# A change to a kernel

A Trainium2 kernel in raw Bass. Each change is traced through the code before it is run; then its result is given, and at the end why.

## The inputs

From the reference program:

~~~python
D_MODEL = 1024
BATCH = 1
SEQ = 128
DEPTH = 1
DEC_BATCH = 1
DEC_SEQ = 512
PAST_LEN = 128
GRID_W = 64
N_HEADS_M = 8
HEAD_DIM_M = 128
D_MLSTM = N_HEADS_M * HEAD_DIM_M
CHUNK = 64
POOL_WINDOWS = (2, 4, 8, 16)
N_POOL_GROUPS = 4
POOL_GROUP_DIM = 128
D_POOL = N_POOL_GROUPS * POOL_GROUP_DIM
N_EXPERT_GROUPS = 4
EXPERTS_PER_GROUP = 4
N_EXPERTS = N_EXPERT_GROUPS * EXPERTS_PER_GROUP
D_EXPERT = 512
TOP_K_IN_GROUP = 2
IN_SPLITS = (D_MLSTM, D_MLSTM, D_MLSTM, D_MLSTM, 4 * N_HEADS_M, D_POOL, D_MODEL, D_MODEL)
D_IN = 4 * D_MLSTM + 4 * N_HEADS_M + D_POOL + 2 * D_MODEL
GATE_OFFSET = 4 * D_MLSTM
EPS = 1e-6
NEG = -1e30
kernel_name = "hybrid_mlstm_pool_hiermoe_diffusion_step"
~~~

The reference program's inputs, by name, type and shape:

~~~text
x_prompt: float32 [1, 128, 1024]
x_sample: float32 [1, 512, 1024]
state_C: float32 [1, 1, 2, 8, 128, 128]
state_n: float32 [1, 1, 2, 8, 128]
state_m: float32 [1, 1, 2, 8]
c: float32 [1, 1024]
c_ctx: float32 [1024]
w_mod: float32 [1, 1024, 6144]
b_mod: float32 [1, 6144]
g_norm1: float32 [1, 1024]
w_in: float32 [1, 1024, 6688]
b_in: float32 [1, 6688]
gn_gain: float32 [1, 1024]
w_pool_grp: float32 [1, 4, 128, 128]
pool_scale: float32 [1, 512]
w_proj_a: float32 [1, 1024, 1024]
w_proj_b: float32 [1, 512, 1024]
w_out: float32 [1, 1024, 1024]
g_norm2: float32 [1, 1024]
w_router_grp: float32 [1, 1024, 4]
b_router_grp: float32 [1, 4]
w_router_exp: float32 [1, 1024, 4, 4]
b_router_exp: float32 [1, 4, 4]
w_exp_gate: float32 [1, 16, 1024, 512]
w_exp_up: float32 [1, 16, 1024, 512]
w_exp_down: float32 [1, 16, 512, 1024]
g_final: float32 [1024]
~~~

## The kernel

This version passes the check below. Parts that the changes do not touch are left out, as marked.

~~~python
import concourse.bass as bass
from concourse import mybir
from contextlib import ExitStack
import numpy as np
F32 = mybir.dt.float32
F32R = mybir.dt.float32r
I32 = mybir.dt.int32
ALU = mybir.AluOpType
ACT = mybir.ActivationFunctionType
AX = mybir.AxisListType.X
P = 128
D = 1024
KT = D // P
TC, TL = 128, 512
T = TC + TL
NT = T // P
NL = TL // P
HALF = T // 2
H = 8
DH = 128
V1 = DH + 1
# ... lines 22 to 27 left out
CH = 2048
NRAW = 4
# ... lines 30 to 33 left out
N_YD = 5
# ... lines 35 to 41 left out
SCALE = DH ** -0.5
N_MOD1 = 8
N_QK, N_V, N_U = 8, 4, 2
N_MOD2 = 16
# ... lines 46 to 59 stand in the diff
C_WT = C_MF + 2
C_THR = C_WT + 4 * NT
C_EPS = C_THR + ROUNDS
C_END = C_EPS + 1
B_IN, B_MOD, G_1, G_2, G_F, G_N, P_S, W_END = 0, 52, 100, 108, 116, 124, 132, 136
class Steps:
    def __init__(self, eng, sem):
        self.eng, self.sem, self.base, self.n = eng, sem, 0, 0
    def on(self, ins):
        ins.then_inc(self.sem, 1)
        self.n += 1
    def wait(self):
        self.eng.wait_ge(self.sem, self.base + self.n)
    def do(self, ins):
        self.on(ins)
# ... lines 75 to 77 left out
def layer_kernel(nc, x_d, c_d, wst_d, wg_d, bg_d, col_d, wpool_d, wr_d, br_d, st_d, m0_d, cst_d,
                 rcnt_d, wexp_d, y_d, so_d, mo_d):
    ctx = ExitStack()
    with ctx:
        base = -(-nc.sbuf_base // 32) * 32
        ctx.enter_context(nc.sbuf_tensor("arena", [P, 207 * 256], F32))
        def at(name, kib, shape, dt=F32):
            return nc.alloc_sbuf_tensor_at(name, shape, dt, offset=base + int(kib * 1024))
        def sem(name):
            return ctx.enter_context(nc.semaphore(name))
        cst = at("cst", 0, [P, C_END])
        ident, ones = cst[:, C_ID:C_ID + P], cst[:, C_ONE:C_ONE + P]
        iota = cst[:, C_IOTA:C_IOTA + P]
        eps = cst[:, C_EPS:C_EPS + 1]
        col = at("col", 4.25, [P, W_END])
        mod = at("mod", 4.875, [P, 48, 2])
        gain = at("gain", 5.25, [P, KT, 2])
        cin = at("cin", 5.3125, [P, KT, 2])
        csil = at("csil", 5.375, [P, KT, 6])
# ... lines 97 to 102 left out
        hss = at("hss", 6.75, [P, NT, H])
# ... lines 104 to 111 left out
        raw = [at(f"raw{s}", 8 + 8 * s, [P, CH]) for s in range(NRAW)]
        whi = [at(f"whi{s}", 40 + 16 * s, [P, CH], F32R) for s in range(2)]
        wlo = [at(f"wlo{s}", 48 + 16 * s, [P, CH], F32R) for s in range(2)]
        hhi = at("hhi", 72, [P, KT, T], F32R)
        hlo = at("hlo", 92, [P, KT, T], F32R)
        hn = at("hn", 112, [P, KT, T])
# ... lines 118 to 123 stand in the diff
        mrow1 = at("mrow1", 92, [4, 8 * P])
        wgr = at("wgr", TMP, [P, KT, GP])
        wgh = at("wgh", TMP + 1.5, [P, KT, GP], F32R)
        wgl = at("wgl", TMP + 3, [P, KT, GP], F32R)
# ... lines 128 to 135 left out
        S = at("S", 51, [P, 20 * P])
        num = at("num", 61, [P, NT, 2, V1])
        qst = at("qst", TMP, [P, TL])
        kst = at("kst", TMP + 2.5, [P, T])
        stC = at("stC", TMP + 11.5, [P, 2, H, V1])
        kw = [[at(f"kw{p}{d}", o, [P, P]) for d, o in enumerate(((172.25, TMP + 2),
# ... lines 142 to 148 stand in the diff
        XP = [at(f"XP{i}", TMP + 2.5 * i, [P, GR, GW + 2 * PAD]) for i in range(2)]
        RP = [at(f"RP{i}", TMP + 5 + 3.75 * i, [P, 2 * GR - 1, GW]) for i in range(2)]
        rcnt = at("rcnt", TMP + 12.5, [P, NG, T])
        CP = [at(f"CP{i}", TMP + 22.5 + 0.625 * i, [P, TC + 2 * PAD]) for i in range(2)]
# ... lines 153 to 161 left out
        eraw = [at(f"eraw{s}", o, [P, CH]) for s, o in enumerate((72, 80, 88, 199.25))]
        ehi = [at(f"ehi{s}", 8 + 16 * s, [P, CH], F32R) for s in range(ESPL)]
        elo = [at(f"elo{s}", 16 + 16 * s, [P, CH], F32R) for s in range(ESPL)]
# ... lines 165 to 194 left out
        ps = ctx.enter_context(nc.psum_tensor("ps", [P, 8, 512], F32))
        def pair(e):
            return ps[:, 2 * (e % 4):2 * (e % 4) + 2, 0:HALF]
        def halves(ap):
            return ap.rearrange("p (a n) -> p a n", a=2)
        def f32(t):
            return t.bitcast(F32)
        d_const, d_st, d_pool, d_wp, d_xr = (sem(n) for n in (
            "d_const", "d_st", "d_pool", "d_wp", "d_xr"))
        d_x = [sem(f"d_x{k}") for k in range(KT // 2)]
        raw_full = [sem(f"raw_full{s}") for s in range(NRAW)]
        raw_free = [sem(f"raw_free{s}") for s in range(NRAW)]
        hi_ready = sem("hi_ready")
        blk_ready, blk_free = sem("blk_ready"), sem("blk_free")
        s_csil, s_sq, s_ssq, s_rstd, s_hn, s_hhi, s_hlo = (sem(n) for n in (
# ... lines 210 to 216 stand in the diff
        m_free, qc5_free, qc1_free, pv6_free, pv7_free = (sem(n) for n in (
            "m_free", "qc5_free", "qc1_free", "pv6_free", "pv7_free"))
        s_o, s_hd, s_yh, s_yl = (sem(n) for n in ("s_o", "s_hd", "s_yh", "s_yl"))
        s_pool, s_ybh, s_mg, s_mgh, s_mgl, s_xr = (sem(n) for n in (
            "s_pool", "s_ybh", "s_mg", "s_mgh", "s_mgl", "s_xr"))
        s_sq2, s_ssq2, s_rs2, s_h2, s_lg, s_ex, s_am, s_rk, s_tkp, s_tk, s_tkl, s_cnt = (sem(n) for n in (
            "s_sq2", "s_ssq2", "s_rs2", "s_h2", "s_lg", "s_ex", "s_am", "s_rk", "s_tkp", "s_tk",
            "s_tkl", "s_cnt"))
        e_full = [sem(f"e_full{s}") for s in range(ERAW)]
        e_free = [sem(f"e_free{s}") for s in range(ERAW)]
        e_hi, e_mm = sem("e_hi"), sem("e_mm")
        e_th, e_act, e_ws, e_sel, e_selp, e_selT, e_cmb, e_add, e_gat, e_aTp = (sem(n) for n in (
            "e_th", "e_act", "e_ws", "e_sel", "e_selp", "e_selT", "e_cmb", "e_add", "e_gat", "e_aTp"))
        e_xgh, e_xgl, e_aTh, e_aTl, e_yh, e_yl = (sem(n) for n in (
            "e_xgh", "e_xgl", "e_aTh", "e_aTl", "e_yh", "e_yl"))
        s_round = sem("s_round")
        s_wtr, s_hn2, s_sum, s_lgp, s_lgT, s_sumf, s_sum1 = (sem(n) for n in (
            "s_wtr", "s_hn2", "s_sum", "s_lgp", "s_lgT", "s_sumf", "s_sum1"))
        s_sqf, s_ssf, s_rsf, s_out = sem("s_sqf"), sem("s_ssf"), sem("s_rsf"), sem("s_out")
        s_yo, s_yp, s_yg, s_sto = (sem(n) for n in ("s_yo", "s_yp", "s_yg", "s_sto"))
        a_steps, v_steps, g_steps = sem("act_steps"), sem("dve_steps"), sem("pool_steps")
        v_head, v_item, a_head = sem("dve_head_steps"), sem("dve_item_steps"), sem("act_loop_steps")
# ... lines 239 to 246 left out
        def _(sp):
# ... lines 248 to 253 left out
            for s in range(NRAW):
                sp.sem_inc(raw_free[s], 1)
            for s in range(ERAW):
                sp.sem_inc(e_free[s], 1)
            def load_raw(i, s):
                sp.wait_ge(raw_free[s], i + 1)
                sp.dma_start(raw[s][:, :], wst_d[i * NRAW + s, :, :]).then_inc(raw_full[s], 16)
# ... lines 261 to 268 left out
            sp.wait_ge(blk_ready, E_OUT)
            for s in range(ERAW):
                if s == ERAW - 1:
                    sp.wait_ge(blk_ready, E_END)
# ... lines 273 to 282 left out
            first, last = list(range(N_YD)), list(range(N_YD, KT))
            order = sorted(first + last, key=lambda k: k * 3 if k < N_YD else (k - N_YD) * 5 + 4)
# ... lines 285 to 289 left out
                sp.dma_start(y_d[:, k, :], yout[:, k, :]).then_inc(s_out, 16)
            sp.wait_ge(s_out, 16 * KT)
            sp.wait_ge(s_sto, 32)
        @block.gpsimd
# ... lines 294 to 300 stand in the diff
                    gp.wait_ge(done[0], k + 1)
                    if k > 1:
                        gp.wait_ge(done[1], k - 1)
# ... lines 304 to 309 stand in the diff
            def pick_rows(h):
                for d in range(2):
                    row = cst[0:R16, bass.ds(h + (C_ID + d * H), 1)]
                    gp.tensor_tensor(pick[d][:, :], ones[0:R16, :], row.broadcast_to([R16, P]),
                                     ALU.mult).then_inc(s_pick, 1)
            pick_rows(0)
            with gp.Fori(1, H) as h:
                gp.wait_ge(s_m, h)
                pick_rows(h)
            gp.wait_ge(pv7_free, 1 + 3 * H)
# ... lines 320 to 323 left out
            gp.wait_ge(s_nm, 1 + H)
# ... lines 325 to 371 left out
            gp.sem_inc(s_pool, 1)
# ... lines 373 to 387 left out
        def _(act):
            act.sem_inc(blk_free, 4)
            st = Steps(act, a_steps)
            def split_hi(slot, use, p):
                act.wait_ge(raw_full[slot], (use + 1) * 16)
                act.activation(whi[p][:, :], raw[slot][:, :], ACT.Copy).then_inc(hi_ready, 1)
# ... lines 394 to 397 left out
            act.activation(csil[:, :, 2:4], cin[:, :, :], ACT.Tanh, scale=0.5).then_inc(s_csil, 1)
            act.activation(wgh[:, :, :], wgr[:, :, :], ACT.Copy).then_inc(s_wgh, 1)
# ... lines 400 to 403 left out
            def mod_row1(b):
                act.wait_ge(raw_free[NRAW - 1], b + 2)
                act.activation(mrow1[:, b * 512:(b + 1) * 512], ps[0:4, 2 + b, :], ACT.Copy)\
                   .then_inc(s_mrow, 1)
            mod_row1(0)
            act.wait_ge(s_ssq, 1)
            inv_rms(halves(rstd[:, :]), ps[:, 0:2, 0:HALF], D, s_rstd)
            split_hi(AT_QK % NRAW, AT_QK // NRAW, 0)
            mod_row1(1)
            for k in range(KT):
                act.wait_ge(s_hn, k + 1)
                act.activation(hhi[:, k, :], hn[:, k, :], ACT.Copy).then_inc(s_hhi, 1)
            act.wait_ge(s_gps, 1)
            act.activation(halves(gI[:, :]), ps[0:R16, 6:8, 0:HALF], ACT.Identity,
                           bias=bg[0:R16, :]).then_inc(s_gate, 1)
            act.activation(halves(gF[:, :]), ps[32:32 + R16, 6:8, 0:HALF], ACT.Identity,
                           bias=bg[32:32 + R16, :]).then_inc(s_gate, 1)
            act.wait_ge(s_lsg, 1)
            st.do(act.activation(gC[:, :], gC[:, :], ACT.Exp, scale=-1.0))
            act.activation(gC[:, :], gC[:, :], ACT.Ln, bias=cst[0:R16, C_ONE:C_ONE + 1])\
# ... lines 424 to 430 stand in the diff
                        act.activation(halves(QK[:, i * 8 + e, :]), pair(e), ACT.Identity,
                                       bias=col[:, bass.ds(i * 8 + e + B_IN, 1)])\
                           .then_inc(blk_free, 1)
            def v_rows(v, e):
                act.wait_ge(blk_ready, e + 1)
                st.on(act.activation(Vt[:, 0:3, v, 0:DH], ps[:, 2 * (e % 4), 0:3 * P].rearrange(
                    "p (t n) -> p t n", n=P), ACT.Copy))
                act.activation(Vt[:, 3:5, v, 0:DH], ps[:, 2 * (e % 4) + 1, 0:2 * P].rearrange(
                    "p (t n) -> p t n", n=P), ACT.Copy).then_inc(blk_free, 1)
            e = E_V
            for v in range(H):
                if v % 2 == 0:
                    c = AT_V + v // 2 + 1
                    split_hi(c % NRAW, c // NRAW, (v // 2 + 1) % 2)
                act.wait_ge(blk_ready, e + 1)
                act.activation(halves(vst[v % 2][:, :]), pair(e), ACT.Identity,
                               bias=col[:, 16 + v:17 + v]).then_inc(blk_free, 1)
# ... lines 448 to 453 left out
            act.wait_ge(blk_ready, E_G8 + 1)
# ... lines 455 to 460 left out
            act.activation(ws_tok[:, :], gps[:, 224:240], ACT.Exp).then_inc(blk_free, 1)
            act.wait_ge(blk_free, 4 + E_U)
            act.activation(ws_tok[:, :], ws_tok[:, :], ACT.Copy, scale=SCALE).then_inc(s_gtok, 1)
            for j in range(N_U):
# ... lines 465 to 467 left out
                for b in range(2):
                    e = E_U + 2 * j + b
                    act.wait_ge(blk_ready, e + 1)
                    act.activation(halves(U[:, 2 * j + b, :]), pair(e), ACT.Identity,
                                   bias=col[:, 24 + 2 * j + b:25 + 2 * j + b]).then_inc(blk_free, 1)
            act.wait_ge(s_gtok, 1)
            def scores_weights(i, hp, last=False):
# ... lines 475 to 478 left out
                def s_out(j):
# ... lines 480 to 482 left out
                    act.activation(S[:, o:o + n], ps[:, b, 0:n], ACT.Copy, scale=SCALE)\
                       .then_inc(s_sev, 1)
# ... lines 485 to 494 left out
                for d in range(2):
                    act.activation(kw[hp][d][:, :], ps[:, 4, 2 * P:3 * P], ACT.Copy,
                                   scale=ws_tok[:, bass.ds(h + d * H, 1)]).then_inc(s_kw, 1)
                for d in range(2):
                    act.activation(dg[d][:, :, :], dg[d][:, :, :], ACT.Exp).then_inc(s_exp, 1)
                if not last:
                    act.activation(kst[:, :], QK[:, h + (H + 1), :], ACT.Copy).then_inc(s_kst, 1)
            def final_state(i, hp):
                h = i * 2 + hp
# ... lines 504 to 527 stand in the diff
            act.wait_ge(s_nm, 1 + H)
            for j in range(N_O):
                c = AT_O + j + 1
                split_hi(c % NRAW, c // NRAW, (j + 1) % 2)
                for b in range(2):
                    e, f = E_O + 2 * j + b, 2 * j + b
                    act.wait_ge(blk_ready, e + 1)
                    act.activation(halves(O[:, f, :]), pair(e), ACT.Tanh, scale=0.5,
                                   bias=col[:, 28 + f:29 + f]).then_inc(blk_free, 1)
                if j == 1:
                    act.wait_ge(s_hd, 1)
                    inv_rms(hss[:, :, :], hss[:, :, :], DH, s_o)
            act.wait_ge(blk_free, 4 + E_TH)
            with act.Fori(0, N_G // NRAW) as i:
                for j in range(NRAW):
                    c = AT_G + j + 1
                    split_hi(c % NRAW, i + c // NRAW, (j + 1) % 2)
                    for b in range(2):
                        f = 2 * j + b
                        act.wait_ge(blk_ready, i * 8 + E_TH + f + 1)
                        act.activation(halves(TH[:, i * 8 + f, :]), pair(E_TH + f), ACT.Tanh,
                                       scale=0.5, bias=col[:, bass.ds(i * 8 + 36 + f, 1)])\
                           .then_inc(blk_free, 1)
            for g in range(NG):
                act.wait_ge(blk_ready, E_PL + g + 1)
                act.activation(halves(ybh[:, g, :]), pair(E_PL + g), ACT.Copy,
                               scale=col[:, P_S + g:P_S + g + 1]).then_inc(s_ybh, 1)
# ... lines 555 to 559 left out
            for j in range(N_A + N_OUT):
# ... lines 561 to 564 left out
                if j < 1 + N_A:
                    act.wait_ge(blk_ready, done[j])
                    split_hi(c % NRAW, c // NRAW, j % 2)
                for k in ks:
                    act.wait_ge(s_mg, k + 1)
                    act.activation(mgh[:, k, :], TH[:, k, :], ACT.Copy).then_inc(s_mgh, 1)
                if j >= 1 + N_A:
                    act.wait_ge(blk_ready, done[j])
# ... lines 573 to 584 left out
            for k in range(KT):
                act.wait_ge(s_hn2, k + 1)
                for c, a, b in ((0, 0, TC), (1, TC, T)):
                    ins = act.activation(h2[:, k, a:b], h2[:, k, a:b], ACT.Identity,
                                         bias=mod[:, 24 + k, c:c + 1], scale=gain[:, k, c:c + 1])
                ins.then_inc(s_h2, 1)
# ... lines 591 to 608 left out
            def tokens_hi(a, count):
                act.wait_ge(e_gat, count)
                act.activation(xgh[:, 4 * a:4 * a + 4, :].rearrange("p (b k) n -> p b (k n)", b=2),
                               ps[:, 4 + 2 * a:6 + 2 * a, :], ACT.Copy).then_inc(e_xgh, 1)
# ... lines 613 to 615 left out
            def act_hi(x, n):
                act.wait_ge(e_aTp, n * 2 + x + 1)
                act.activation(aTh[:, :, :].rearrange("p f n -> p (f n)"), ps[:, 0, :],
                               ACT.Copy).then_inc(e_aTh, 1)
            def out_hi(x, n):
                act.wait_ge(e_mm, n * ECH + 10 + 2 * x)
                act.wait_ge(e_ws, n + 1)
                act.activation(yh[:, x, :].rearrange("p (a n) -> p a n", a=2), ps[:, 2:4, :],
                               ACT.Copy, scale=wslot[:, x:x + 1]).then_inc(e_yh, 1)
# ... lines 625 to 660 left out
            inv_rms(halves(rs2[:, :]), ps[:, 0:2, 0:HALF], D, s_rsf)
        @block.vector
        def _(dve):
            st = Steps(dve, v_steps)
            def split_lo(slot, p, ci):
                dve.wait_ge(hi_ready, ci + 1)
                dve.tensor_tensor(wlo[p][:, :], raw[slot][:, :], f32(whi[p][:, :]), ALU.subtract)\
                   .then_inc(raw_free[slot], 1)
            def by(ap, shape):
                return ap.broadcast_to(shape)
            dve.sem_inc(m_free, 1)
            dve.sem_inc(s_nm, 1)
            dve.sem_inc(qc5_free, 1)
            dve.sem_inc(qc1_free, 1)
            dve.sem_inc(pv6_free, 1)
            dve.sem_inc(pv7_free, 1)
            dve.memset(csil[:, :, 0:2], 0.0).then_inc(s_csil, 1)
            dve.memset(csil[:, :, 4:6], 0.0).then_inc(s_csil, 1)
            dve.wait_ge(d_const, 16 * N_SMALL)
            dve.wait_ge(s_csil, 3)
            sl = csil[:, :, 2:4]
            st.do(dve.scalar_tensor_tensor(sl, sl, 1.0, cin[:, :, :], ALU.add, ALU.mult))
            dve.tensor_scalar(sl, sl, 0.5, None, ALU.mult).then_inc(s_csil, 1)
            st.on(dve.tensor_scalar(col[:, 28:52], col[:, 28:52], 0.5, None, ALU.mult))
            st.on(dve.tensor_scalar(half_gn[:, :], col[:, G_N:G_N + KT], 0.5, None, ALU.mult))
            dve.wait_ge(s_wgh, 1)
            dve.tensor_tensor(wgl[:, :, :], wgr[:, :, :], f32(wgh[:, :, :]), ALU.subtract)\
# ... lines 688 to 691 left out
            split_lo(AT_QK % NRAW, 0, 0)
            dve.wait_ge(s_modT, 1)
            rows = ps[:, 4, 0:32].rearrange("p (j c) -> p j c", c=2)
            st.do(dve.tensor_tensor(mod[:, 0:16, :], rows,
                                    by(col[:, B_MOD:B_MOD + 16].unsqueeze(2), [P, 16, 2]), ALU.add))
            st.do(dve.scalar_tensor_tensor(gain[:, :, :], mod[:, 8:16, :], 1.0,
                                           by(col[:, G_1:G_1 + KT].unsqueeze(2), [P, KT, 2]),
                                           ALU.add, ALU.mult))
            def input_lo(k):
                dve.wait_ge(s_hhi, k + 1)
                dve.tensor_tensor(hlo[:, k, :], hn[:, k, :], f32(hhi[:, k, :]), ALU.subtract)\
                   .then_inc(s_hlo, 1)
            for k in range(KT):
                for c, a, b in ((0, 0, TC), (1, TC, T)):
                    ins = dve.tensor_scalar(hn[:, k, a:b], hn[:, k, a:b], gain[:, k, c:c + 1],
                                            mod[:, k, c:c + 1], ALU.mult, ALU.add)
                ins.then_inc(s_hn, 1)
# ... lines 709 to 711 left out
            dve.wait_ge(s_gate, 2)
            st.on(dve.tensor_scalar(gB[:, :], gF[:, :], 0.0, None, ALU.min))
            dve.scalar_tensor_tensor(gC[:, :], gF[:, :], -1.0, gF[:, :], ALU.mult, ALU.max)\
               .then_inc(s_lsg, 1)
# ... lines 716 to 724 stand in the diff
            def scans(dst_f, dst_b, src, initial, op):
                for (a, b), ini in zip(segs, initial):
                    st.on(dve.tensor_tensor_scan(dst_f[:, a:b], gOne[:, a:b], src[:, a:b], ini,
                                                 ALU.mult, op))
# ... lines 729 to 735 left out
            dve.wait_ge(s_init, 1)
            scans(gA, gB, gF, (0.0, 0.0), ALU.add)
            pick(gF[:, :], gA[:, :], gB[:, :])
            split_lo((AT_V + 2) % NRAW, 0, CV + 2)
            st.do(dve.tensor_tensor(gA[:, :], gI[:, :], gF[:, :], ALU.subtract))
# ... lines 741 to 743 left out
            st.on(dve.scalar_tensor_tensor(gC[:, :], gF[:, :], -1.0, gB[:, :], ALU.mult, ALU.subtract))
# ... lines 745 to 756 left out
            def exponents(i, hp):
                h = i * 2 + hp
                dve.wait_ge(s_m, h + 1)
                for d in range(2):
                    neg = cst[:, (C_NEGF, C_NEGB)[d]:(C_NEGF, C_NEGB)[d] + P]
                    for t in range(NT):
                        src = ps[:, 4, d * P:(d + 1) * P] if t == 0 else \
                            ps[:, 2 + d, (t - 1) * P:t * P]
                        ins = dve.scalar_tensor_tensor(
                            DG[hp][d][:, t, :], src, a_tok[:, t, bass.ds(h + d * H, 1)], neg,
                            ALU.add, ALU.min)
                    ins.then_inc(s_tdg, 1)
            def products(i, hp):
                h, dg, off = i * 2 + hp, DG[hp], OFF[hp]
                dve.wait_ge(s_sev, h * 5 + 5)
                for d in range(2):
# ... lines 773 to 776 left out
                    ins = dve.tensor_tensor(diag, diag, S[:, :].rearrange(
                        "p (j x) -> p j x", x=TL + P)[:, 0:NL, 0:P], ALU.mult)
                    if d == 1:
                        ins.then_inc(m_free, 1)
                    dve.tensor_tensor(dg[d][:, 0, :], dg[d][:, 0, :], S[:, 2048:2048 + P], ALU.mult)
                    for j in (range(0, 3), range(1, 4))[d]:
                        o = (OFF_F, OFF_B)[d][j - d]
                        t0, n = ((j + 1) * P, (3 - j) * P) if d == 0 else (0, j * P)
                        ins = dve.tensor_tensor(off[d][:, o:o + n], off[d][:, o:o + n],
                                                S[:, j * TL + t0:j * TL + t0 + n], ALU.mult)
# ... lines 787 to 797 stand in the diff
                    "p (d n) -> p d n", n=V1)).then_inc(pv6_free, 1)
                for t in range(NL):
                    dve.wait_ge(s_pv, h * 6 + 2 + t)
                    qc, qs = ((5, qc5_free), (1, qc1_free))[t % 2]
# ... lines 802 to 808 stand in the diff
                                      ALU.add).then_inc(pf, 1)
            def outputs(i, hp, last=False):
                h = i * 2 + hp
# ... lines 812 to 815 left out
                em = em_tok[:, :, :].rearrange("p t (d h) -> p t d h", d=2)[:, :, :, bass.ds(h, 1)]
                den = num[:, :, :, DH:V1]
                rv = rinv[:, :, :].unsqueeze(3)
# ... lines 819 to 821 left out
                nn = num[:, :, :, 0:DH]
                hs.do(dve.tensor_tensor(nn, nn, by(rinv[:, :, :].unsqueeze(3), [P, NT, 2, DH]),
                                        ALU.mult))
                dve.wait_ge(s_pv, h * 6 + 6)
                dve.tensor_tensor(Vt[:, :, h, 0:DH], num[:, :, 0, 0:DH], num[:, :, 1, 0:DH],
# ... lines 827 to 848 left out
            dve.wait_ge(s_nm, 1 + H)
# ... lines 850 to 852 left out
            for t in range(NT):
                hv = Vt[:, t, :, 0:DH]
                st.do(dve.tensor_tensor(tmp, hv, hv, ALU.mult))
                ins = dve.tensor_reduce(hss[:, t, :], tmp, AX, ALU.add)
                if t < NT - 1:
                    st.do(ins)
                else:
                    ins.then_inc(s_hd, 1)
# ... lines 861 to 868 left out
            for k in range(KT):
                e = E_Y + k
                dve.wait_ge(blk_free, 4 + E_Y)
                dve.wait_ge(blk_ready, e + 1)
                st.on(dve.scalar_tensor_tensor(Y[:, k, 0:3 * P], O[:, k, 0:3 * P], 1.0,
                                               ps[:, 2 * (e % 4), 0:3 * P], ALU.add, ALU.mult))
                dve.scalar_tensor_tensor(Y[:, k, 3 * P:T], O[:, k, 3 * P:T], 1.0,
                                         ps[:, 2 * (e % 4) + 1, 0:2 * P], ALU.add, ALU.mult)\
                   .then_inc(blk_free, 1)
# ... lines 878 to 880 left out
            for g in range(NG):
                dve.wait_ge(s_ybh, g + 1)
                dve.scalar_tensor_tensor(halves(ybl[:, g, :]), pair(E_PL + g),
                                         col[:, P_S + g:P_S + g + 1], halves(f32(ybh[:, g, :])),
                                         ALU.mult, ALU.subtract).then_inc(blk_free, 1)
            split_lo((AT_B + 1) % NRAW, 1, CB + 1)
            for k in range(KT):
                dve.wait_ge(s_yh, k + 1)
                dve.scalar_tensor_tensor(hlo[:, k, :], Y[:, k, :], half_gn[:, k:k + 1],
                                         f32(hhi[:, k, :]), ALU.mult, ALU.subtract).then_inc(s_yl, 1)
                e = E_B + k
                dve.wait_ge(blk_ready, e + 1)
                dve.scalar_tensor_tensor(halves(TH[:, k, :]), halves(TH[:, k, :]), 1.0, pair(e),
                                         ALU.add, ALU.mult).then_inc(blk_free, 1)
# ... lines 895 to 899 left out
            for k in range(KT):
                e = E_A + k
                dve.wait_ge(blk_free, 4 + E_B + k + 1)
                dve.wait_ge(blk_ready, e + 1)
                dve.scalar_tensor_tensor(halves(TH[:, KT + k, :]), halves(TH[:, KT + k, :]), 1.0,
                                         pair(e), ALU.add, ALU.mult).then_inc(blk_free, 1)
                dve.wait_ge(blk_free, 4 + e + 1)
                dve.tensor_tensor(TH[:, k, :], TH[:, k, :], TH[:, KT + k, :], ALU.add)\
                   .then_inc(s_mg, 1)
                if k % 2 == 1:
# ... lines 910 to 912 left out
                    for kk in (k - 1, k):
                        dve.wait_ge(s_mgh, kk + 1)
                        dve.tensor_tensor(mgl[:, kk, :], TH[:, kk, :], f32(mgh[:, kk, :]),
                                          ALU.subtract).then_inc(s_mgl, 1)
# ... lines 917 to 920 left out
            for k in range(KT):
                e = E_OUT + k
                dve.wait_ge(blk_ready, e + 1)
# ... lines 924 to 930 left out
                dve.sem_inc(blk_free, 1)
                dve.sem_inc(s_xr, 1)
# ... lines 933 to 948 left out
            def token_lo(t):
                dve.wait_ge(s_tk, t + 1)
                dve.tensor_tensor(tkl[:, t, :].rearrange("p (a n) -> p a n", a=2),
                                  ps[:, 4 + 2 * (t % 2):6 + 2 * (t % 2), :],
                                  f32(tkh[:, t, :]).rearrange("p (a n) -> p a n", a=2),
                                  ALU.subtract).then_inc(s_tkl, 1)
# ... lines 955 to 977 left out
            dve.tensor_tensor(t4[:, :, :], gl, over(gm, EG), ALU.subtract).then_inc(s_ex, 1)
# ... lines 979 to 989 left out
            dve.tensor_tensor(ed, v2, v1, ALU.subtract).then_inc(s_ex, 1)
# ... lines 991 to 1001 left out
            dve.sem_inc(s_am, 1)
# ... lines 1003 to 1055 left out
            def act_lo(x, n):
                dve.wait_ge(e_aTh, n * 2 + x + 1)
                dve.tensor_tensor(aTl[:, :, :].rearrange("p f n -> p (f n)"), ps[:, 0, :],
                                  f32(aTh[:, :, :]).rearrange("p f n -> p (f n)"),
                                  ALU.subtract).then_inc(e_aTl, 1)
            def out_lo(x, n):
                dve.wait_ge(e_yh, n * 2 + 3 + x)
                dve.wait_ge(e_ws, n + 1)
                dve.scalar_tensor_tensor(yl[:, x, :].rearrange("p (a n) -> p a n", a=2),
                                         ps[:, 2:4, :], wslot[:, x:x + 1],
                                         f32(yh[:, x, :]).rearrange("p (a n) -> p a n", a=2),
                                         ALU.mult, ALU.subtract).then_inc(e_yl, 1)
# ... lines 1068 to 1117 left out
        def _(pe):
            def mm(out, lhsT, rhs, start, stop):
                return nc.tensor.matmul(out, lhsT, rhs, start=start, stop=stop)
# ... lines 1121 to 1128 left out
            def block_out(e, wh, wl, kt, at_w, rh, rl, ready=None):
                groups = [(pair(e)[:, a, :], cut_half(a)) for a in range(2)]
                for k in range(kt):
                    if ready is not None:
                        pe.wait_ge(ready, k + 1)
                    o = at_w + k * P
                    last = three(groups, wh[:, o:o + P], wl[:, o:o + P], rh[:, k, :], rl[:, k, :],
                                 k == 0, k == kt - 1)
                return last
            def chunk_split(slot, use):
                pe.wait_ge(raw_free[slot], use + 2)
            def dense(c, p, e0, i=0, rh=hhi, rl=hlo, kt=KT, per_i=0, ready=None):
                chunk_split(c % NRAW, i + c // NRAW)
                for b in range(CH // (kt * P)):
                    pe.wait_ge(blk_free, i * per_i + e0 + b + 1)
                    block_out(e0 + b, whi[p], wlo[p], kt, b * kt * P, rh, rl,
                              ready if b == 0 else None).then_inc(blk_ready, 1)
            def mod_chunk(slot, use, out, c2):
                pe.wait_ge(raw_full[slot], (use + 1) * 16)
                for k in range(KT):
                    last = mm(out, csil[:, k, 2 - 2 * c2:6 - 2 * c2],
                              raw[slot][:, k * 2 * P:(k + 1) * 2 * P],
                              k == 0 and c2 == 0, k == KT - 1 and c2 == 1)
                last.then_inc(raw_free[slot], 1)
            def square_sums(sq, summed, done):
                pe.wait_ge(summed, KT - 1)
                for a in range(2):
                    last = mm(ps[:, a, 0:HALF], ones, sq[:, 0, a * HALF:(a + 1) * HALF], True, True)
# ... lines 1157 to 1159 left out
            for c in range(N_MOD1):
                q = c // 2
                mod_chunk(c % NRAW, c // NRAW, ps[0:4, 2 + q // 2, (q % 2) * 2 * P:
# ... lines 1163 to 1165 left out
            for b in range(8):
                pe.wait_ge(s_mrow, b // 4 + 1)
                last = nc.tensor.transpose(ps[:, 4, 4 * b:4 * b + 4], mrow1[:, b * P:(b + 1) * P],
                                           ident[0:4, 0:4])
            last.then_inc(s_modT, 1)
            pe.wait_ge(s_wgl, 1)
            for k in range(KT):
                pe.wait_ge(s_hlo, k + 1)
                last = three([(ps[0:GP, 6 + a, 0:HALF], cut_half(a)) for a in range(2)],
                             wgh[:, k, :], wgl[:, k, :], hhi[:, k, :], hlo[:, k, :],
# ... lines 1176 to 1184 stand in the diff
                for t in range(NT):
                    last = nc.tensor.transpose(
                        ps[:, 2 * (e % 4) + t // 3, (t % 3) * P:(t % 3 + 1) * P],
                        vst[v % 2][:, t * P:(t + 1) * P], ident)
                last.then_inc(blk_ready, 1)
            e = E_V
            for v in range(H):
                c, p = AT_V + v // 2, (v // 2) % 2
                if v % 2 == 0:
                    chunk_split(c % NRAW, c // NRAW)
                pe.wait_ge(blk_free, e + 1)
                block_out(e, whi[p], wlo[p], KT, (v % 2) * KT * P, hhi, hlo).then_inc(blk_ready, 1)
                e += 1
                if v:
                    v_rows(v - 1, e)
                    e += 1
            v_rows(H - 1, e)
            pe.wait_ge(s_grow, 1)
            pe.wait_ge(blk_free, E_G8 + 1)
            g0 = 2 * (E_G8 % 4)
            for t in range(NT):
                for src, o in ((gA, 0), (gI, 64), (gC, 144)):
                    if t or src is not gI:
                        nc.tensor.transpose(ps[:, g0, o + t * R16:o + (t + 1) * R16],
                                            src[:, t * P:(t + 1) * P], ident[0:R16, 0:R16])
            nc.tensor.transpose(ps[:, g0, 224:240], gF[:, 0:P], ident[0:R16, 0:R16])\
              .then_inc(blk_ready, 1)
            for j in range(N_U):
                dense(AT_U + j, j % 2, E_U + 2 * j)
# ... lines 1214 to 1226 stand in the diff
                pe.wait_ge(s_pick, h * 2 + 2)
                pe.wait_ge(m_free, h + 1)
                for d in range(2):
                    mm(ps[:, 2 + d, :], pick[d][:, :], negM[:, TC:T], True, True)
                for d in range(2):
                    mm(ps[:, 4, d * P:(d + 1) * P], pick[d][:, :], negM[:, 0:TC], True, True)
# ... lines 1233 to 1246 stand in the diff
                       True, True).then_inc(s_sc, 1)
            def values(i, hp, last=False):
                h = i * 2 + hp
                def pv(t, bank, free):
                    pe.wait_ge(*free)
                    for d in range(2):
                        tiles = [t] if t == 0 else (range(1, t + 1), range(t, NT))[d]
                        for s in tiles:
                            if s == t:
                                w = DG[hp][d][:, t, :]
                            elif d == 0:
                                o = OFF_F[s - 1] + (t - s - 1) * P
                                w = OFF[hp][0][:, o:o + P]
                            else:
                                o = OFF_B[s - 2] + (t - 1) * P
                                w = OFF[hp][1][:, o:o + P]
# ... lines 1263 to 1270 stand in the diff
                if not last:
# ... lines 1272 to 1278 stand in the diff
                       qst[:, t * P:(t + 1) * P], stC[:, :, h, :], True, True)
                    pv(t + 1, (7, 6)[t % 2],
                       (pv7_free, h * 3 + 1 + t // 2) if t % 2 == 0
                       else (pv6_free, h * 3 + 2 + t // 2))
                pe.wait_ge(s_kw, h * 2 + 2)
                pe.wait_ge(pv7_free, h * 3 + 3)
                for d in range(2):
# ... lines 1286 to 1312 stand in the diff
            for k in range(H):
                e = E_Y + k
                pe.wait_ge(s_hd, 1 + NT)
                pe.wait_ge(blk_free, e + 1)
                for t in range(NT):
                    last = nc.tensor.transpose(
                        ps[:, 2 * (e % 4) + t // 3, (t % 3) * P:(t % 3 + 1) * P],
                        Vt[:, t, k, 0:DH], ident)
                last.then_inc(blk_ready, 1)
            with pe.Fori(0, N_G // NRAW) as i:
                for j in range(NRAW):
                    dense(AT_G + j, j % 2, E_TH + 2 * j, i, per_i=8)
            pe.wait_ge(s_pool, 1)
            pe.wait_ge(d_wp, 16)
            for g in range(NG):
                e = E_PL + g
                pe.wait_ge(blk_free, e + 1)
                for a in range(2):
                    last = mm(pair(e)[:, a, :], wpool[:, g, :], U[:, g, a * HALF:(a + 1) * HALF],
                              True, True)
                last.then_inc(blk_ready, 1)
            pe.wait_ge(blk_free, 4 + E_B)
# ... lines 1335 to 1342 left out
            pe.wait_ge(blk_free, 4 + E_END)
# ... lines 1344 to 1370 left out
            mm(out, ones, cum[:, :, :], False, True).then_inc(s_rk, 1)
# ... lines 1372 to 1481 left out
def _constants():
# ... lines 1483 to 1495 left out
    cnt = np.zeros((NG, T), np.float32)
    def width(n, w):
        i = np.arange(n)
        return np.clip(i - w // 2 + w, 0, n) - np.clip(i - w // 2, 0, n)
    for g, w in enumerate(WIN):
        cnt[g, :TC] = width(TC, w)
        cnt[g, TC:] = np.outer(width(GR, w), width(GW, w)).ravel()
    return c, np.ascontiguousarray(np.broadcast_to(1 / cnt, (P, NG, T)), dtype=np.float32)
def _layout(i):
    i = {k: np.asarray(v) for k, v in i.items()}
    fm = lambda a: a.T.reshape(KT, P, -1).transpose(1, 0, 2)
    cols = lambda v: v.reshape(-1, P).T
    def chunks(w, kt):
        nb, per = w.shape[1] // P, CH // (kt * P)
        return w.reshape(kt, P, nb, P).transpose(2, 1, 0, 3).reshape(
            nb // per, per, P, kt * P).transpose(0, 2, 1, 3).reshape(nb // per, P, CH)
    w, b = i["w_in"][0], i["b_in"][0]
    g0 = 4 * D
# ... lines 1514 to 1521 stand in the diff
    bg = np.zeros((GP, 1), np.float32)
    for dst, src in ((0, 0), (8, 16), (32, 8), (40, 24)):
        wg[:, :, dst:dst + H] = w[:, g0 + src:g0 + src + H].reshape(KT, P, H).transpose(1, 0, 2)
        bg[dst:dst + H, 0] = b[g0 + src:g0 + src + H]
    col = np.concatenate([cols(b[qkvu]), cols(b[late]), cols(i["b_mod"][0]), cols(i["g_norm1"][0]),
                          cols(i["g_norm2"][0]), cols(i["g_final"]), cols(i["gn_gain"][0]),
                          cols(i["pool_scale"][0])], axis=1)
    wr = np.concatenate([i["w_router_grp"][0], i["w_router_exp"][0].reshape(D, NE)], 1)
    br = np.concatenate([i["b_router_grp"][0], i["b_router_exp"][0].reshape(NE)])
    st = np.concatenate([i["state_C"][0, 0], i["state_n"][0, 0][..., None]], -1)
    up = lambda a: a.reshape(NPAIR, 2, 2, 4, P, DE).transpose(0, 1, 2, 4, 3, 5).reshape(
        NPAIR, 2, 2, P, CH)
    down = i["w_exp_down"][0].reshape(NPAIR, 4, 2, P, D).transpose(0, 1, 3, 2, 4).reshape(
        NPAIR, 4, P, CH)
    gu = np.stack([up(i["w_exp_gate"][0]), up(i["w_exp_up"][0])], 2).reshape(NPAIR, 8, P, CH)
    ex = np.concatenate([gu, down], 1)
    cst, rcnt = _constants()
    return dict(
        x=fm(np.concatenate([i["x_prompt"][0], i["x_sample"][0]])),
# ... lines 1541 to 1565 left out
~~~

## The check

Each version is built for the chip and then run in the instruction-level simulator with its race detector on. The run must end, and the outputs must be finite and agree with the reference within bounds. A version can fail by a data race, a semaphore race, a deadlock, NaN or inf, wrong values, a read of memory that it has not written, or a refusal by the build. The simulator fills memory that was never written with NaN and refuses most reads of bytes that still belong to an earlier tile.

## Change 1, to the kernel above

~~~diff
--- before.py
+++ after.py
@@ -46,14 +46,16 @@
 N_O, N_G, N_B, N_A, N_OUT = 4, 8, 2, 4, 4
 N_DENSE = N_MOD1 + N_QK + N_V + N_U + N_MOD2 + N_O + N_G + N_B + N_A + N_OUT
 AT_QK = N_MOD1
-AT_V = AT_QK + N_QK
+QSTEP = 3
+AT_V = AT_QK + QSTEP * N_QK
 AT_U = AT_V + N_V
-AT_MOD2 = AT_U + N_U
-AT_O = AT_MOD2 + N_MOD2
+AT_O = AT_U + N_U
 AT_G = AT_O + N_O
 AT_B = AT_G + N_G
 AT_A = AT_B + N_B
 AT_OUT = AT_A + N_A
+def mod_chunk_at(k):
+    return AT_QK + QSTEP * (k // 2) + 1 + k % 2
 C_ID, C_ONE, C_FWD, C_BWD, C_STRICT, C_IOTA, C_NEGF, C_NEGB = (P * i for i in range(8))
 C_MF = 8 * P
 C_MB = C_MF + 1
@@ -118,6 +120,7 @@
         xT = at("xT", 132, [P, KT, T])
         rstd = at("rstd", 172.5, [P, T])
         QK = at("QK", 112, [P, 2 * H, T])
+        macc = at("macc", 152, [P, 2, CH])
         Vt = at("Vt", 152, [P, NT, H, V1])
         U = at("U", 172.75, [P, NG, T])
         TMP = 182.75
@@ -142,7 +145,6 @@
                                                                  (202.3125, 202.8125))[p])]
               for p in range(2)]
         pick = [at("pick0", 71.25, [R16, P]), at("pick1", 193.75, [R16, P])]
-        mrow = at("mrow", 203.3125, [4, 2 * P])
         O = at("O", 132, [P, KT, T])
         Y = at("Y", 112, [P, KT, T])
         TH = at("TH", 132, [P, 2 * KT, T])
@@ -210,7 +212,8 @@
             "s_csil", "s_sq", "s_ssq", "s_rstd", "s_hn", "s_hhi", "s_hlo"))
         s_wgh, s_wgl, s_gps, s_gate, s_lsg, s_grow, s_gtok = (sem(n) for n in (
             "s_wgh", "s_wgl", "s_gps", "s_gate", "s_lsg", "s_grow", "s_gtok"))
-        s_init, s_mrow, s_modT = sem("s_init"), sem("s_mrow"), sem("s_modT")
+        s_init, s_mrow, s_modT, s_macc, s_mod2 = (sem(n) for n in (
+            "s_init", "s_mrow", "s_modT", "s_macc", "s_mod2"))
         s_pick, s_qst, s_kst, s_m, s_kw, s_sc, s_sev, s_tdg, s_exp, s_p, s_pv, s_nm = (
             sem(n) for n in ("s_pick", "s_qst", "s_kst", "s_m", "s_kw", "s_sc", "s_sev", "s_tdg",
                              "s_exp", "s_p", "s_pv", "s_nm"))
@@ -294,7 +297,6 @@
         def _(gp):
             st = Steps(gp, g_steps)
             gp.memset(gOne[:, :], 1.0).then_inc(s_init, 1)
-            gp.memset(Vt[:, :, :, DH:V1], 1.0).then_inc(s_init, 1)
             def sum_squares(sq, done, n=KT):
                 gp.wait_ge(done[0], 1)
                 for k in range(1, n):
@@ -304,6 +306,8 @@
                     gp.tensor_tensor(sq[:, 0, :], sq[:, 0, :], sq[:, k, :], ALU.add)\
                       .then_inc(done[1], 1)
             sum_squares(hn, (s_sq, s_sum1))
+            gp.wait_ge(s_modT, 1 + N_QK // NRAW)
+            gp.memset(Vt[:, :, :, DH:V1], 1.0).then_inc(s_init, 1)
             gp.wait_ge(s_gtok, 1)
             gp.dma_start(stC[:, :, :, :], st_d).then_inc(d_st, 16)
             gp.wait_ge(blk_ready, E_O)
@@ -424,7 +428,8 @@
                .then_inc(s_gate, 1)
             with act.Fori(0, N_QK // NRAW) as i:
                 for j in range(NRAW):
-                    split_hi((j + 1) % NRAW, i + AT_QK // NRAW + (j + 1) // NRAW, (j + 1) % 2)
+                    c = AT_QK + QSTEP * (j + 1)
+                    split_hi(c % NRAW, i * QSTEP + c // NRAW, (j + 1) % 2)
                     for b in range(2):
                         e = 2 * j + b
                         act.wait_ge(blk_ready, i * 8 + e + 1)
@@ -504,24 +509,16 @@
                 act.wait_ge(s_pv, h * 6 + 6)
                 act.activation(stC[:, :, h, :], ps[:, 7, 0:2 * V1].rearrange(
                     "p (d n) -> p d n", n=V1), ACT.Copy).then_inc(pv7_free, 1)
-            def mod_row(i, hp):
-                c1 = AT_MOD2 + 2 * hp + 1
-                act.wait_ge(raw_free[c1 % NRAW], i + c1 // NRAW + 2)
-                act.activation(mrow[:, :], ps[0:4, 0, 0:2 * P], ACT.Copy).then_inc(s_mrow, 1)
             act.activation(kst[:, :], QK[:, H, :], ACT.Copy).then_inc(s_kst, 1)
             scores_weights(0, 0)
-            mod_row(0, 0)
             with act.Fori(0, H // 2 - 1) as i:
                 scores_weights(i, 1)
                 final_state(i, 0)
-                mod_row(i, 1)
                 scores_weights(i + 1, 0)
                 final_state(i, 1)
-                mod_row(i + 1, 0)
             i = H // 2 - 1
             scores_weights(i, 1, last=True)
             final_state(i, 0)
-            mod_row(i, 1)
             act.wait_ge(s_p, H)
             split_hi(AT_O % NRAW, AT_O // NRAW, 0)
             final_state(i, 1)
@@ -716,9 +713,37 @@
             dve.wait_ge(s_gate, 3)
             st.wait()
             st.do(dve.tensor_tensor(gF[:, :], gB[:, :], gC[:, :], ALU.subtract))
+            def mod_sum(c, k, i):
+                slot, use = c % NRAW, i * QSTEP + c // NRAW
+                dve.wait_ge(raw_full[slot], (use + 1) * 16)
+                for q in range(2):
+                    ck = csil[:, k, 2 + q:3 + q]
+                    if k == 0:
+                        ins = dve.tensor_scalar(macc[:, q, :], raw[slot][:, :], ck, None, ALU.mult)
+                    else:
+                        if q == 0:
+                            dve.wait_ge(s_macc, i * KT + k)
+                        else:
+                            before = mod_chunk_at(k - 1)
+                            dve.wait_ge(raw_free[before % NRAW], i * QSTEP + before // NRAW + 2)
+                        ins = dve.scalar_tensor_tensor(macc[:, q, :], raw[slot][:, :], ck,
+                                                       macc[:, q, :], ALU.mult, ALU.add)
+                    ins.then_inc(s_macc if q == 0 else raw_free[slot], 1)
             with dve.Fori(0, N_QK // NRAW) as i:
                 for j in range(NRAW):
-                    split_lo((j + 1) % NRAW, (j + 1) % 2, i * 4 + j + 1)
+                    c = AT_QK + QSTEP * (j + 1)
+                    dve.wait_ge(hi_ready, i * 4 + j + 2)
+                    dve.tensor_tensor(wlo[(j + 1) % 2][:, :], raw[c % NRAW][:, :],
+                                      f32(whi[(j + 1) % 2][:, :]), ALU.subtract)\
+                       .then_inc(raw_free[c % NRAW], 1)
+                    for k in (2 * j, 2 * j + 1):
+                        mod_sum(mod_chunk_at(k), k, i)
+                dve.wait_ge(s_modT, i + 2)
+                dve.tensor_tensor(mod[:, bass.ds(i * 16 + 16, 16), :],
+                                  ps[:, 6, HALF:HALF + 32].rearrange("p (j c) -> p j c", c=2),
+                                  by(col[:, bass.ds(i * 16 + B_MOD + 16, 16)].unsqueeze(2),
+                                     [P, 16, 2]), ALU.add).then_inc(s_mod2, 1)
+                dve.wait_ge(s_mod2, i + 1)
             split_lo((AT_V + 1) % NRAW, 1, CV + 1)
             mf, mb = cst[0:R16, C_MF:C_MF + 1], cst[0:R16, C_MB:C_MB + 1]
             segs = ((0, TC), (TC, T))
@@ -787,11 +812,6 @@
                 ins.then_inc(s_p, 1)
             def numerators(i, hp):
                 h = i * 2 + hp
-                dve.wait_ge(s_modT, h + 2)
-                dve.tensor_tensor(mod[:, bass.ds(h * 4 + 16, 4), :],
-                                  ps[:, 5, 0:8].rearrange("p (j c) -> p j c", c=2),
-                                  by(col[:, bass.ds(h * 4 + B_MOD + 16, 4)].unsqueeze(2),
-                                     [P, 4, 2]), ALU.add).then_inc(qc5_free, 1)
                 dve.wait_ge(s_nm, h + 1)
                 dve.wait_ge(s_pv, h * 6 + 1)
                 dve.tensor_copy(num[:, 0, :, :], ps[:, 6, 0:2 * V1].rearrange(
@@ -802,7 +822,7 @@
                     wi = wi_tok[:, t + 1, :].rearrange("p (d h) -> p d h", d=2)[:, :, bass.ds(h, 1)]
                     dve.tensor_tensor(num[:, t + 1, :, :], ps[:, qc, 0:2 * V1].rearrange(
                         "p (d n) -> p d n", n=V1), by(wi, [P, 2, V1]), ALU.mult).then_inc(qs, 1)
-                    dve.wait_ge(qs, (h * 3 + 3 if qc == 5 else h * 2 + 2) + t // 2)
+                    dve.wait_ge(qs, h * 2 + 2 + t // 2)
                     pb, pf = ((7, pv7_free), (6, pv6_free))[t % 2]
                     dve.tensor_tensor(num[:, t + 1, :, :], num[:, t + 1, :, :],
                                       ps[:, pb, 0:2 * V1].rearrange("p (d n) -> p d n", n=V1),
@@ -1176,9 +1196,26 @@
                              k == 0, k == KT - 1)
             last.then_inc(s_gps, 1)
             pe.wait_ge(s_gate, 2)
+            def mod_columns(i):
+                for q in range(2):
+                    for b in range(16):
+                        o = HALF + 2 * b + q
+                        last = mm(ps[:, 6, o:o + 1], macc[:, q, b * P:(b + 1) * P], ones[:, 0:1],
+                                  True, True)
+                last.then_inc(s_modT, 1)
             with pe.Fori(0, N_QK // NRAW) as i:
                 for j in range(NRAW):
-                    dense(AT_QK + j, j % 2, 2 * j, i, per_i=8)
+                    c = AT_QK + QSTEP * j
+                    pe.wait_ge(raw_free[c % NRAW], i * QSTEP + c // NRAW + 2)
+                    for b in range(2):
+                        e = 2 * j + b
+                        pe.wait_ge(blk_free, i * 8 + e + 1)
+                        block_out(e, whi[j % 2], wlo[j % 2], KT, b * KT * P, hhi, hlo)\
+                            .then_inc(blk_ready, 1)
+                c = mod_chunk_at(KT - 1)
+                pe.wait_ge(s_macc, i * KT + KT)
+                pe.wait_ge(raw_free[c % NRAW], i * QSTEP + c // NRAW + 2)
+                mod_columns(i)
             def v_rows(v, e):
                 pe.wait_ge(blk_free, 4 + E_V + max(2 * v - 1, 0) + 1)
                 pe.wait_ge(blk_free, e + 1)
@@ -1214,13 +1251,6 @@
             pe.wait_ge(blk_free, 4 + E_O)
             pe.wait_ge(d_st, 16)
             pe.wait_ge(s_init, 2)
-            def mod_columns(h):
-                pe.wait_ge(s_mrow, h + 3)
-                pe.wait_ge(qc5_free, h * 3 + 1)
-                for b in range(2):
-                    ins = mm(ps[:, 5, 4 * b:4 * b + 4], mrow[:, b * P:(b + 1) * P], ident[0:4, 0:4],
-                             True, True)
-                ins.then_inc(s_modT, 1)
             def scores(i, hp):
                 h = i * 2 + hp
                 first = isinstance(h, int) and h == 0
@@ -1233,14 +1263,11 @@
                 pe.wait_ge(s_kst, h + 1)
                 nc.tensor.transpose(ps[:, 4, 2 * P:3 * P], kst[:, 0:P], ident).then_inc(s_m, 1)
                 if not first:
-                    pe.wait_ge(s_mrow, h + 2)
                     pe.wait_ge(s_sev, h * 5)
                 mm(ps[:, 0, 0:P], kst[:, 0:P], QK[:, h, 0:P], True, True).then_inc(s_sc, 1)
                 if not first:
                     pe.wait_ge(qc1_free, h * 2 - 1)
                 for j in range(NL):
-                    if j == 2 and not first:
-                        mod_columns(h - 1)
                     if j:
                         pe.wait_ge(s_sev, h * 5 + j)
                     mm(ps[:, (j + 1) % 2, :], kst[:, (j + 1) * P:(j + 2) * P], QK[:, h, TC:T],
@@ -1263,8 +1290,6 @@
                             ins = mm(ps[:, bank, d * V1:(d + 1) * V1], w, Vt[:, s, h, :],
                                      s == tiles[0], s == tiles[-1])
                     ins.then_inc(s_pv, 1)
-                if last:
-                    mod_columns(h)
                 pe.wait_ge(s_p, h + 1)
                 pv(0, 6, (pv6_free, h * 3 + 1))
                 pe.wait_ge(s_qst, h + 1)
@@ -1272,7 +1297,7 @@
                     pe.wait_ge(s_sev, h * 5 + 10)
                 for t in range(NL):
                     if t % 2 == 0:
-                        pe.wait_ge(qc5_free, h * 3 + 2 + t // 2)
+                        pe.wait_ge(qc5_free, h * 2 + 1 + t // 2)
                     else:
                         pe.wait_ge(qc1_free, h * 2 + 1 + t // 2)
                     mm(ps[:, (5, 1)[t % 2], 0:2 * V1].rearrange("p (d n) -> p d n", n=V1),
@@ -1286,27 +1311,18 @@
                     ins = mm(ps[:, 7, d * V1:(d + 1) * V1], kw[hp][d][:, :], Vt[:, 0, h, :],
                              True, True)
                 ins.then_inc(s_pv, 1)
-            def mod_pair(i, hp):
-                for c2 in range(2):
-                    c = AT_MOD2 + 2 * hp + c2
-                    mod_chunk(c % NRAW, i + c // NRAW, ps[0:4, 0, 0:2 * P], c2)
             scores(0, 0)
-            pe.wait_ge(s_sev, 5)
-            mod_pair(0, 0)
             with pe.Fori(0, H // 2 - 1) as i:
                 scores(i, 1)
                 values(i, 0)
-                mod_pair(i, 1)
                 scores(i + 1, 0)
                 values(i, 1)
-                mod_pair(i + 1, 0)
             i = H // 2 - 1
             scores(i, 1)
             values(i, 0)
-            mod_pair(i, 1)
             values(i, 1, last=True)
             for s_, v_ in ((pv6_free, 1 + 3 * H), (pv7_free, 1 + 3 * H), (qc1_free, 1 + 2 * H),
-                           (qc5_free, 1 + 3 * H), (m_free, 1 + H), (s_sev, 5 * H)):
+                           (qc5_free, 1 + 2 * H), (m_free, 1 + H), (s_sev, 5 * H)):
                 pe.wait_ge(s_, v_)
             for j in range(N_O):
                 dense(AT_O + j, j % 2, E_O + 2 * j)
@@ -1514,8 +1530,12 @@
     pool, ga, gb = g0 + 4 * H, g0 + 4 * H + NG * P, g0 + 4 * H + NG * P + D
     qkvu = np.r_[0:3 * D, pool:pool + NG * P]
     late = np.r_[3 * D:4 * D, gb:gb + D, ga:ga + D]
-    wm = i["w_mod"][0].reshape(KT, P, -1, 2, 2, P).transpose(2, 4, 1, 0, 3, 5).reshape(-1, P, CH)
-    wst = np.concatenate([wm[:N_MOD1], chunks(w[:, qkvu], KT), wm[N_MOD1:], chunks(w[:, late], KT),
+    wm = i["w_mod"][0]
+    wm1 = wm[:, :2 * D].reshape(KT, P, -1, 2, 2, P).transpose(2, 4, 1, 0, 3, 5).reshape(-1, P, CH)
+    wm2 = wm[:, 2 * D:].reshape(KT, P, 2, CH).transpose(2, 0, 1, 3).reshape(N_QK, 2, P, CH)
+    first = chunks(w[:, qkvu], KT)
+    qk_mod = np.concatenate([first[:N_QK, None], wm2], 1).reshape(-1, P, CH)
+    wst = np.concatenate([wm1, qk_mod, first[N_QK:], chunks(w[:, late], KT),
                           chunks(i["w_proj_b"][0], NG), chunks(i["w_proj_a"][0], KT),
                           chunks(i["w_out"][0], KT)])
     wg = np.zeros((P, KT, GP), np.float32)
~~~

### Trace

1. Hunks in order.
- Constants: `QSTEP = 3`, `AT_V`, `AT_U`, `AT_O`, `mod_chunk_at`.
- Arena: `macc` at 152 KiB, `mrow` removed.
- Semaphores: `s_macc`, `s_mod2` added.
- GpSimd: the `Vt` ones memset moves behind `s_modT`.
- ACT: QK split indices; `mod_row` removed.
- DVE: `mod_sum`, the `mod` add from bank 6, the bank 5 add removed, `qc5_free` counts.
- PE: new `mod_columns` into bank 6, QK loop rewritten, `mod_pair` and its waits removed, `qc5_free` counts.
- Host: `wst` order.

2. Chunk numbers. `AT_QK` = 8, `AT_V` = 8+24 = 32, `AT_U` = 36, `AT_O` = 38. The old `AT_O` was 8+8+4+2+16 = 38, so everything from O on keeps its slots. In trip i=0 the QK chunks are 8, 11, 14, 17 and the mod chunks 9, 10, 12, 13, 15, 16, 18, 19. A trip is 12 chunks, three uses per slot, which `i * QSTEP` adds. The last ACT split, i=1, j=3, is 20+12 = 32 = `AT_V`. These agree.

3. Host layout. `wm2` is flat in i*8+k; pair n = 4i+j holds 2n and 2n+1 = 8i+k. The stream order is QK, mod, mod, as `mod_chunk_at` says. `macc[p, q, n]` becomes the sum over k of w times c, and a ones column sums over p. Column 320+2b+q is read as (j c) into `mod[16+16i+b, q]`. The values are right.

4. Could the ring deadlock? At j=0 DVE waits for the high part of chunk 11 (slot 3, freed by chunk 7), then handles 9 and 10. Chunk 14 needs slot 2, freed by chunk 10, already done. At j=3, chunk 20 needs slot 0, freed by chunk 16 at j=2. No wait looks forward.

5. Counts in `mod_sum`. Chunk 9 is slot 1, use 2: `raw_free[1]` is 1 at the start, 3 after chunks 1 and 5, and 4 after chunk 9. The wait of k=1, q=1 is `+ 2` = 4. For k=7 in trip 0 the predecessor is chunk 18, slot 2, use 4, wait 6. `s_macc` orders the q=0 chain at i*8+k. Each accumulation waits for its predecessor; the Trainium skill's VectorE page says that DRAIN does not make a same-engine read-after-write safe.

6. Is `csil` visible to DVE as a scalar? DVE has waited for `s_modT` 1, and that increment follows PE's mod matmuls over `csil`; the PE wait on `s_csil` lies in left-out lines. `ck` is a legal [P,1] fp32 operand.

7. Does `macc` share bytes with something live? It covers 152 to 168 KiB; `xT` and `QK` end at 152, and `Vt` occupies 152 to 172.16. The old memset filled `Vt` columns from the start, so that space was otherwise idle. DVE's k=0 overwrite in trip 1 follows `dve.wait_ge(s_modT, i + 2)`, after PE's reads. ACT's first `Vt` write follows transposes that PE issues after `mod_columns(1)`. GpSimd waits for `s_modT` 3 = 1+2. Its memset touches column 128 only, ACT columns 0:128, so the bytes are disjoint. `s_init` 1 still comes from `gOne`, and PE waits for 2.

8. `qc5_free` now gets two increments per head. With 1 at the start, PE waits 2h+1 and 2h+2; DVE waits 2h+2 and 2h+3 after its increments. The final value is 1+2H. Bank 0 in `scores` loses `s_mrow` together with its only other reader, and `s_sev` remains.

9. Bank 6 in `mod_columns`: `o = HALF + 2 * b + q` gives columns 320 to 351. `pair(e)` with e%4 = 3 is banks 6 and 7, columns 0:320, so the bytes differ but the bank and all four quadrants are the same. The question is whether ACT has finished reading `pair(7)` when PE writes there.

10. PE, trip 0: for e=7 it waits `blk_free` ≥ 8. ACT put 4 there at the start, so this proves four evacuations, e=0..3. It then issues block 7, increments `blk_ready`, and before `mod_columns(0)` waits only `s_macc` ≥ 8 and `raw_free[3]` ≥ 6 (chunk 19). No `blk_free` wait stands between.

11. Do those two waits imply ACT's read of block 7? Both come from DVE's sums of chunk 19. DVE got there through `hi_ready` 5, the split of chunk 20. ACT makes that split at the top of j=3, before `act.wait_ge(blk_ready, i * 8 + e + 1)` for e=6 and e=7. Slot 3 being loaded with chunk 19 needs only chunk 15 freed, again DVE. Nothing reaches the ACT read `act.activation(halves(QK[...]), pair(e), ...)` for e=7. The order is open, and trip 1 repeats it with block 15.

12. How near are they in time? After block 5, ACT splits chunk 20, DVE forms its low part and runs four 2048-element fp32 passes for chunks 18 and 19, while PE runs blocks 6 and 7. Both routes are of the order of ten microseconds, and ACT starts its 640-column read exactly when block 7 ends. PE can write bank 6 within that read. The Trainium skill's PSUM page says that a TensorE write and a ScalarE read in one bank and quadrant collide even at disjoint columns, and that guarding is by bank and quadrant.

13. The other side of bank 6: DVE reads columns 320:352 after `s_modT`. The next PE write into bank 6 is block 3 of trip 1, needing chunk 23's low part, which DVE makes after `s_mod2`. After trip 1, e=19 uses V chunk 33, whose `split_lo` also follows `s_mod2`. That side is closed. `start=True` clears bank 6's bits only after block 7's group has ended, so no sum is lost.

14. The counts, layouts and buffer lives hold. One access stays open on every trip: PE's mod columns into bank 6 against ACT's evacuation of the last QK block in that bank. No semaphore path orders them. The forecast is a PSUM bank conflict; the residual chance is that the detector compares only bytes or that timing separates the two.

Verdict before the run: it fails with a data race (chance of passing: 36 in 100).

### Result

The version failed with a data race.

~~~text
PsumBankConflict: PSUM bank conflict (core 0): PE WRITE(ps) and the earlier Activation READ(ps) both use PSUM bank 6, partitions 0-31, and nothing orders them: the earlier instruction is Activation instruction #39 and engine PE is only synchronized with Activation instructions through #37.
Prior Instruction I-819 : ACT Activation out=[dt.float32@QK_83_set:R[Activation_tmp_817][[10240, 128], [1, 640]]] in=[dt.float32@ps_set+3072:[[4096, 128], [512, 2], [1, 320]], dt.float32@col_50_set:R[Activation_tmp_811][[136, 128], [1, 1]], 1, 0] func=ActivationFunctionType.Identity  update:S[blk_free]++1
Current Instruction I-3649 :  PE Matmult wait:S[raw_free3]>=R[PE_tmp_3542] out=[dt.float32@ps_set+3392:[[4096, 128], [1, 1]]] in=[dt.float32@cst_49_set+128:[[1052, 128], [1, 1]], dt.float32@macc_84_set:[[4096, 128], [1, 128]]] start_tensor_calc=True stop_tensor_calc=True tile_size=(128, 128) tile_position=(0, 0) 
~~~

## Trying a fix

Steps 9 to 11 found this fault. Bank 6 starts at `ps_set+3072`, which I-819 reads for block 7; I-3649 writes column 320 at `+3392`. PE knows Activation through #37, so #39 is unordered. PE needs block 7's `blk_free` increment before `mod_columns(i)`, in each trip.

~~~diff
--- before.py
+++ after.py
@@ -1213,4 +1213,5 @@
                         block_out(e, whi[j % 2], wlo[j % 2], KT, b * KT * P, hhi, hlo)\
                             .then_inc(blk_ready, 1)
+                pe.wait_ge(blk_free, i * 8 + 12)
                 c = mod_chunk_at(KT - 1)
                 pe.wait_ge(s_macc, i * KT + KT)
~~~

`blk_free` starts at 4 and ACT adds one per block, so `i * 8 + 12` counts all eight evacuations of the trip, in both trips. ACT's reads need only `blk_ready`, never the mod columns, so no cycle arises. DVE's later read of bank 6 follows `s_modT` and inherits the order. The remaining risk is a second fault that this stop hid, in the removed waits of the head loop or in left-out lines. Chance of passing: 82 in 100.

The patched version passed the check.

The run confirms that the added `blk_free` wait orders the mod columns behind the bank's reader; the patched version was not run on a chip. It cures the fault and gives up the overlap of block 7's evacuation with `mod_columns`. The forecast's "never the mod columns" is too strong: trip 1's later blocks need low parts that DVE forms after trip 0's columns. That `i * 8 + 12` counts exactly the evacuations so far assumes that no left-out line adds to `blk_free` before the loop ends.

## Why change 1 failed

The deciding rule is bank and quadrant rather than bytes, from the Trainium skill's PSUM page. That page measures a TensorE write with a ScalarE read at disjoint columns as a collision error, in which the reader mostly gets wrong data, so results on a chip would be at risk whenever the two overlap in time. Before the change the mod columns went to bank 5 under `qc5_free`, and in the QK loop each block's `blk_free` wait guarded the reuse of its banks.

The trace in hindsight. Steps 10 and 11 decided it, and they hold.

Step 13's "That side is closed" and step 14's "One access stays open" are false for the failing version. Step 13 tests DVE's read of bank 6 only against later PE writes. That read was also unordered with ACT's e=7 read, and the PSUM page counts two readers as a collision. The patched version closes this pair too, since the `blk_free` wait precedes `mod_columns` and so precedes `s_modT`.

Step 14's doubt whether the detector compares bytes is settled: it reports banks. Step 12's microseconds were an estimate. Step 6's `s_csil` wait on PE, step 7's idle space under `Vt` and the value of `E_V` behind step 13 rest on left-out lines.

To carry over. When a matmul result is put into unused columns of a PSUM bank that other blocks also use, check that semaphores order each access to that bank and quadrant against every access there by another engine, two reads included; disjoint columns do not order them.
